# A change to a kernel

A Trainium2 kernel in Tile. Each change is traced through the code before it is run; then its result is given, and at the end why.

## The inputs

From the reference program:

~~~python
D_MODEL = 2048
BATCH = 1
SEQ = 256
DEPTH = 1
DEC_BATCH = 8
DEC_SEQ = 8
PAST_LEN = 2048
PAGE_SIZE = 128
D_MIX = 2 * D_MODEL
GATE_WIDTH = D_MIX // 2
GATE_HEADS = 16
GATE_HEAD_DIM = GATE_WIDTH // GATE_HEADS
CHUNK = 128
SSM_WIDTH = D_MIX - GATE_WIDTH
SSM_HEAD_DIM = 64
SSM_HEADS = SSM_WIDTH // SSM_HEAD_DIM
SSM_GROUPS = 4
SSM_STATE = 128
SSM_CONV = 4
SSM_CHUNK = 128
SSM_CONV_DIM = SSM_WIDTH + 2 * SSM_GROUPS * SSM_STATE
IN_DIM = 2 * GATE_WIDTH + SSM_WIDTH + SSM_CONV_DIM + SSM_HEADS
D_FF = 11 * D_MODEL // 4
FFN_CONV = 3
EPS = 1e-6
kernel_name = "hybrid_chunkmlp_ssd_convffn_step"
_drawn_inputs = setup_inputs
def setup_inputs(seed: int = 0) -> dict:
    key = jax.random.key(seed)
    ks = jax.random.split(key, 32)
    nrm = jax.random.normal
    f32 = jnp.float32
    dt0 = jnp.exp(jax.random.uniform(ks[12], (DEPTH, SSM_HEADS), f32, np.log(1e-3), np.log(1e-1)))
    return {
        "x_prompt": nrm(ks[0], (BATCH, SEQ, D_MODEL), f32),
        "x_sample": nrm(ks[1], (DEC_BATCH, DEC_SEQ, D_MODEL), f32),
        "state_ssm": 0.1 * nrm(ks[2], (DEPTH, DEC_BATCH, SSM_HEADS, SSM_HEAD_DIM, SSM_STATE), f32),
        "state_ssm_conv": nrm(ks[3], (DEPTH, DEC_BATCH, SSM_CONV - 1, SSM_CONV_DIM), f32),
        "state_ffn_conv": nrm(ks[4], (DEPTH, DEC_BATCH, FFN_CONV - 1, 2 * D_FF), f32),
        "norm_mix_pre": 1.0 + 0.1 * nrm(ks[5], (DEPTH, D_MODEL), f32),
        "w_in": nrm(ks[6], (DEPTH, D_MODEL, IN_DIM), f32) * D_MODEL ** -0.5,
        "gate_ln_g": 1.0 + 0.1 * nrm(ks[7], (DEPTH, GATE_WIDTH), f32),
        "gate_ln_b": 0.01 * nrm(ks[8], (DEPTH, GATE_WIDTH), f32),
        "gate_w_s": nrm(ks[9], (DEPTH, GATE_HEADS, CHUNK, CHUNK), f32) * CHUNK ** -0.5,
        "gate_b_s": 1.0 + 0.1 * nrm(ks[10], (DEPTH, GATE_HEADS, CHUNK), f32),
        "ssm_conv_w": nrm(ks[11], (DEPTH, SSM_CONV, SSM_CONV_DIM), f32) * SSM_CONV ** -0.5,
        "ssm_conv_b": 0.01 * nrm(ks[13], (DEPTH, SSM_CONV_DIM), f32),
        "ssm_dt_bias": dt0 + jnp.log(-jnp.expm1(-dt0)),
        "ssm_a_log": jnp.log(jax.random.uniform(ks[14], (DEPTH, SSM_HEADS), f32, 1.0, 16.0)),
        "ssm_d": 1.0 + 0.1 * nrm(ks[15], (DEPTH, SSM_HEADS), f32),
        "ssm_norm_w": 1.0 + 0.1 * nrm(ks[16], (DEPTH, SSM_WIDTH), f32),
        "w_out": nrm(ks[17], (DEPTH, D_MIX, D_MODEL), f32) * D_MIX ** -0.5,
        "norm_mix_post": 1.0 + 0.1 * nrm(ks[18], (DEPTH, D_MODEL), f32),
        "norm_ffn_pre": 1.0 + 0.1 * nrm(ks[19], (DEPTH, D_MODEL), f32),
        "ffn_w_up": nrm(ks[20], (DEPTH, D_MODEL, 2 * D_FF), f32) * D_MODEL ** -0.5,
        "ffn_conv_w": nrm(ks[21], (DEPTH, FFN_CONV, 2 * D_FF), f32) * FFN_CONV ** -0.5,
        "ffn_conv_b": 0.01 * nrm(ks[22], (DEPTH, 2 * D_FF), f32),
        "ffn_w_down": nrm(ks[23], (DEPTH, D_FF, D_MODEL), f32) * D_FF ** -0.5,
        "norm_ffn_post": 1.0 + 0.1 * nrm(ks[24], (DEPTH, D_MODEL), f32),
    }
def setup_inputs(seed=0):
    import zlib
    import numpy as np
    out = dict(_drawn_inputs(seed))
    spreads = {}
    factors = {'gate_ln_b': 5.747, 'ssm_conv_b': 3.861, 'ffn_conv_b': 6.964}
    for name, (base, spread) in spreads.items():
        noise = np.random.default_rng([zlib.crc32(name.encode()), seed]).standard_normal(out[name].shape)
        drawn = base * np.exp(spread * noise) if base else spread * noise
        out[name] = __import__('jax').numpy.asarray(drawn.astype(out[name].dtype))
    for name, factor in factors.items():
        out[name] = (out[name] * factor).astype(out[name].dtype)
    return out
~~~

## The kernel

This version passes the check below. Parts that the changes do not touch are left out, as marked.

~~~python
from contextlib import ExitStack, nullcontext
from itertools import chain, islice, repeat
import concourse.bass as bass
import concourse.tile as tile
from concourse import mybir
from concourse._compat import with_exitstack
from concourse.masks import make_block_diagonal, make_identity, make_lower_triangular, make_upper_triangular
F32 = mybir.dt.float32
F32R = mybir.dt.float32r
I32 = mybir.dt.int32
AF = mybir.ActivationFunctionType
ALU = mybir.AluOpType
PSUM = bass.MemoryType.PSUM
DRAM = bass.MemoryType.DRAM
P = 128
# ... lines 16 to 18 left out
NT = NP + NS
D = 2048
KD = D // P
DFF = 5632
NF = DFF // P
NH = 32
EPS = 1e-6
EARLY = 10
D_COL = 4 * KD + 120 + 8 * NF
U0, V0, Z0, X0, B0, C0, DT0 = 0, 2048, 4096, 6144, 8192, 8704, 9216
@with_exitstack
def hybrid_step(
# ... lines 31 to 33 left out
    x_tok, cols, w_in, gate_ln_g, gate_ln_b, gate_wT, gate_w8, gate_b_s,
    ssm_dt_bias, ssm_a_log, w_out, ffn_w_up, ffn_w_down,
    o_y, o_ssm_p, o_sconv_p, o_fconv_p, o_v_p,
    o_ssm_s, o_sconv_s, o_fconv_s, o_v_s,
):
    nc = tc.nc
    act, dve, pool, pe, sp = nc.scalar, nc.vector, nc.gpsimd, nc.tensor, nc.sync
    w_in, w_out, ffn_w_up, ffn_w_down = w_in[0], w_out[0], ffn_w_up[0], ffn_w_down[0]
    cp = ctx.enter_context(tc.tile_pool(name="cp", bufs=1))
    dr = ctx.enter_context(tc.tile_pool(name="dr", bufs=1, space=DRAM))
    wp = ctx.enter_context(tc.tile_pool(name="wp", bufs=3))
    tp = ctx.enter_context(tc.tile_pool(name="tp", bufs=2))
    mm = ctx.enter_context(tc.tile_pool(name="mm", bufs=4, space=PSUM))
    ms = ctx.enter_context(tc.tile_pool(name="ms", bufs=4, space=PSUM))
    def misc(name):
        return ms.tile([P, 512], F32, tag="ms", name=name)
    ident = cp.tile([P, P], F32, name="ident")
    with tc.high_priority(offset=200000):
        make_identity(nc, ident)
# ... lines 53 to 59 stand in the diff
    later = cp.tile([P, P], F32, name="later")
    bd2 = cp.tile([P, P], F32, name="bd2")
    bsel = cp.tile([P, 4], F32, name="bsel")
# ... lines 63 to 69 stand in the diff
        make_block_diagonal(nc, bd2, TS)
        for r in range(4):
            rs = slice(32 * r, 32 * r + 32)
            pool.tensor_copy(bsel[rs], bd2[rs, rs].rearrange("p (b t) -> p b t", b=4)[:, :, 0])
        for r in range(2):
            rs = slice(64 * r, 64 * r + 64)
            dve.tensor_tensor(out=upper_s[rs], in0=upper[rs, rs], in1=bd2[rs, rs], op=ALU.mult)
        pool.memset(cmask, 1.0)
# ... lines 78 to 85 stand in the diff
    def first():
        return tc.high_priority(offset=200000)
    slab_load = []
    def slab(src):
        n = src.shape[2]
        with tc.high_priority(offset=100000):
            m = n * src.shape[1]
            raw = wp.tile([P, 1024], F32, tag="wraw", name="wraw", bufs=3)
            slab_load.append(sp.dma_start(raw[:, :m].rearrange("p (a n) -> p a n", n=n), src).ins)
            hi = wp.tile([P, 1024], F32R, tag="whi", name="whi", bufs=3)
            act.copy(hi[:, :m], raw[:, :m])
            lo = wp.tile([P, 1024], F32R, tag="wlo", name="wlo", bufs=3)
            dve.tensor_tensor(out=lo[:, :m], in0=raw[:, :m], in1=hi[:, :m].bitcast(F32), op=ALU.subtract)
        def block(k, c):
            o = k * n + c * P
            return hi[:, o:o + P], lo[:, o:o + P]
        return block
    def accumulate(ps, w, xhi, xlo, first, last):
        whi, wlo = w
        pe.matmul(ps, whi, xhi, start=first, stop=False)
        pe.matmul(ps, whi, xlo, start=False, stop=False)
        return pe.matmul(ps, wlo, xhi, start=False, stop=last).ins
    def rows_of(w, k0, nk, c0, n):
        return w[k0 * P:(k0 + nk) * P, c0:c0 + n].rearrange("(k p) n -> p k n", p=P)
    hT = [None, None]
    bg = []
    def tick():
        while bg:
            try:
                next(bg[0])
                return
            except StopIteration:
                bg.pop(0)
# ... lines 119 to 128 stand in the diff
                for k in range(nk):
                    kt = k0 + k
# ... lines 131 to 138 stand in the diff
                cuts.append((k0, 1 if k0 < small else 2))
                k0 += cuts[-1][1]
        cuts += [(k, 4) for k in range(k0, KD, 4)]
        there = None
        for cut in cuts[:ahead] if ready else []:
            there = ready(*cut)
        for i, (k0, nk) in enumerate(cuts):
            with tc.issue_after(there or after) if there or after and i > 1 else nullcontext():
                if ready and i + ahead < len(cuts):
# ... lines 148 to 193 stand in the diff
        pd_last.append(made)
    def rsqrt_of(ss, scale, n, rows=P):
        v = tp.tile([P, n], F32, tag=f"rs_v{n}", name="rs_v")[:rows]
        r = tp.tile([P, n], F32, tag=f"rs_r{n}", name="rs_r", bufs=3)[:rows]
        t = tp.tile([P, n], F32, tag=f"rs_t{n}", name="rs_t")[:rows]
        dve.tensor_scalar(out=v, in0=ss, scalar1=scale, scalar2=EPS, op0=ALU.mult, op1=ALU.add)
        dve.tensor_scalar(out=r.bitcast(I32), in0=v.bitcast(I32), scalar1=-0.5, scalar2=float(0x5F3759DF),
                          op0=ALU.mult, op1=ALU.add)
        for _ in range(3):
            dve.scalar_tensor_tensor(out=t, in0=v, scalar=-0.5, in1=r, op0=ALU.mult, op1=ALU.mult)
            dve.tensor_tensor(out=t, in0=t, in1=r, op=ALU.mult)
            ins = dve.scalar_tensor_tensor(out=r, in0=t, scalar=1.5, in1=r, op0=ALU.add, op1=ALU.mult).ins
        rsqrt_ins.append(ins)
        return r
    rsqrt_ins = []
    def token_sums(*sqs):
        ps = misc("tsum")
        for c, o in enumerate((0, P, NT - P)):
            for i, sq in enumerate(sqs):
                pe.matmul(ps[:, c:c + 1], sq[:, o:o + P], ones[:, 0:1], start=i == 0, stop=i == len(sqs) - 1)
        return ps[:, 0:3]
    def spread(r, out=None):
        ps = misc("spread")
        for c, o in ((2, NT - P), (0, 0), (1, P)):
            pe.transpose(ps[:, o:o + P], r[:, c:c + 1].to_broadcast([P, P]), ident)
        if out is not None:
            act.copy(out, ps[:, :NT])
        return ps[:, :NT]
    def add_square(total, x, begins, adder=pool, place=("sq", 2)):
        if begins:
            act.activation(total, x, AF.Square)
        else:
            sq = tp.tile([P, NT], F32, tag=place[0], name="sq", bufs=place[1])
            act.activation(sq, x, AF.Square)
            adder.tensor_tensor(out=total, in0=total, in1=sq, op=ALU.add)
    dacs_d = dr.tile([NH, NT + NS], F32, name="dacs_d")
    tot_d = dr.tile([NH, NB], F32, name="tot_d")
    hp = ctx.enter_context(tc.tile_pool(name="hp", bufs=1))
    hT[0] = hp.tile([P, KD, NT], F32R, tag="h_hi", name="h_hi")
    hT[1] = hp.tile([P, KD, NT], F32R, tag="h_lo", name="h_lo")
    r1 = hp.tile([P, NT], F32, name="r1")
    acc = hp.tile([P, KD, NT], F32, name="acc_mix")
# ... lines 236 to 238 left out
    prm_at = dict(zip(("norm", "sc", "fw0", "fw1", "fw2", "fb"),
# ... lines 240 to 242 left out
    def params():
        with tc.issue_after(slab_load[-1]):
            sp.dma_start(prm, cols)
            sp.dma_start(sst, sconv)
            sp.dma_start(bias_bc, ssm_dt_bias[0:1, :].broadcast_to([P, NH]))
            sp.dma_start(a_bc, ssm_a_log[0:1, :].broadcast_to([P, NH]))
        there = tp.tile([P, 1], F32, name="r1_there")
        behind_r1.append(pool.tensor_copy(there, r1[:, 0:1]).ins)
    def scaled(ps, func, out):
        ev = tp.tile([P, NT], F32, tag="pv", name="ev", bufs=4)
        with first():
            dve.tensor_tensor(out=ev, in0=ps[:, :NT], in1=r1, op=ALU.mult)
        act.activation(out, ev, func)
    def split(hi, lo, x, scale=None):
        if scale is None:
            act.copy(hi, x)
            dve.tensor_tensor(out=lo, in0=x, in1=hi.bitcast(F32), op=ALU.subtract)
        else:
            act.activation(hi, x, AF.Copy, scale=scale)
            dve.scalar_tensor_tensor(out=lo, in0=x, scalar=scale, in1=hi.bitcast(F32), op0=ALU.mult, op1=ALU.subtract)
    def out_parts(pool_, name):
        return (pool_.tile([P, 4, NT], F32R, tag=f"{name}hi", name=f"{name}hi"),
                pool_.tile([P, 4, NT], F32R, tag=f"{name}lo", name=f"{name}lo"))
# ... lines 266 to 268 left out
    def fourfold(out, x):
        for i in range(2):
            act.copy(out[:, :, i], x[:, :, 32 * i:32 * i + 32].unsqueeze(2).to_broadcast([P, 4, 4, 32]))
        return out.rearrange("p k i q t -> p k (i q t)")
    with ExitStack() as mctx:
# ... lines 274 to 278 left out
        def conv_proj(c0, k0, out):
            def evac(j, ps):
                k = k0 + j
                pad = op.tile([P, LP], F32, tag="pad", name="pad", bufs=4)
                tokp = pad[:, 259:347].rearrange("p (b r) -> p b r", r=11)
                with first():
                    pool.memset(pad[:, 0:3], 0.0)
                    pool.tensor_copy(tokp[:, :, 0:3], sst[:, k])
                with first():
                    dve.tensor_tensor(out=pad[:, 3:259], in0=ps[:, :NP], in1=r1[:, :NP], op=ALU.mult)
                    dve.tensor_tensor(out=tokp[:, :, 3:11], in0=ps[:, NP:NT].rearrange("p (b t) -> p b t", b=NB),
                                      in1=r1[:, NP:].rearrange("p (b t) -> p b t", b=NB), op=ALU.mult)
                t = op.tile([P, LP], F32, tag="cv", name="cv", bufs=2)
                n = 344
                act.activation(t[:, :n], pad[:, 0:n], AF.Identity, scale=col(prm_at["sc"][0] + k), bias=col(prm_at["sc"][1] + k))
                for r in range(1, 4):
                    dve.scalar_tensor_tensor(out=t[:, :n], in0=pad[:, r:r + n], scalar=col(prm_at["sc"][0] + 24 * r + k), in1=t[:, :n],
                                             op0=ALU.mult, op1=ALU.add)
                pool.tensor_copy(sst[:, k], tokp[:, :, 8:11])
                pool.tensor_copy(pts[:, k, :], pad[:, 256:259])
                o = out(j)
# ... lines 300 to 306 stand in the diff
            return xs
        dt = op.tile([P, 5, NH], F32, name="dt")
        nda = op.tile([P, 3, NH], F32, name="nda")
        dec = op.tile([P, 5, NH], F32, name="dec")
        ed = op.tile([P, 4, 4], F32, name="ed")
        tote = op.tile([P, NH, NB], F32, name="tote")
        def steps():
            ps_dt = mm.tile([P, 512], F32, tag="mm", name="ps_dt")
            for s in range(2):
                wb = slab(rows_of(w_in, 8 * s, 8, DT0 - 96, P))
                for k in range(8):
                    kt = 8 * s + k
                    accumulate(ps_dt[:, :NT], wb(k, 0), hT[0][:, kt, :], hT[1][:, kt, :], kt == 0, kt == KD - 1)
            dtf = op.tile([P, NT + NS + 2 * P], F32, tag="dtf", name="dtf", bufs=1)
            dve.tensor_tensor(out=dtf[96:, :NT], in0=ps_dt[96:, :NT], in1=r1[96:], op=ALU.mult)
            pool.tensor_copy(dtf[96:, NT:NT + NS], dtf[96:, NP:NT])
            for i in range(2):
                pool.tensor_copy(dtf[96:, (3 + i) * P:(4 + i) * P].rearrange("p (q t) -> p q t", q=4),
                                 dtf[96:, NP + 32 * i:NP + 32 * i + 32].unsqueeze(1).to_broadcast([32, 4, 32]))
            yield
            ps = misc("dt_ps")
# ... lines 328 to 330 left out
            dve.tensor_tensor(out=dt, in0=ps[:, :H5].rearrange("p (c h) -> p c h", c=5),
                              in1=bias_bc.unsqueeze(1).to_broadcast([P, 5, NH]), op=ALU.add)
            e = op.tile([P, 5, NH], F32, name="sp_e")
            q = dec
            z2 = tp.tile([P, NT], F32, tag="pv", name="sp_z2", bufs=4)[:, :5 * NH].rearrange("p (c h) -> p c h", c=5)
            act.activation(e, dt, AF.Abs)
            act.activation(e, e, AF.Exp, scale=-1.0)
            dve.tensor_scalar(out=q, in0=e, scalar1=2.0, scalar2=None, op0=ALU.add)
# ... lines 339 to 385 left out
            later_s = tp.tile([P, NT], F32, tag="pv", name="later_s", bufs=4)[:NS, :2 * P].rearrange("p (r q t) -> p r q t", r=2, q=4)
            for r in range(2):
                rs = slice(32 * r, 32 * r + 32)
                pool.tensor_tensor(out=later_s[:, r], in0=later[:NS, rs].unsqueeze(1).to_broadcast([NS, 4, 32]),
                                   in1=bd[:, rs].unsqueeze(1).to_broadcast([NS, 4, 32]), op=ALU.mult)
                pe.matmul(ps[:, (3 + r) * NH:(4 + r) * NH], later_s[:, r].rearrange("p q t -> p (q t)"), da[:NS, 2],
                          start=True, stop=True)
            act.activation(dec.rearrange("p c h -> p (c h)"), ps[:, :H5], AF.Exp)
            dve.tensor_tensor(out=dt[:, 3:5], in0=dt[:, 3:5], in1=dec[:, 3:5], op=ALU.mult)
            sp.dma_start(tote, tot_d.unsqueeze(0).broadcast_to([P, NH, NB]))
            act.activation(tote, tote, AF.Exp)
        with tc.tile_pool(name="gp", bufs=1) as gp:
            vt = gp.tile([P, 3, D], F32, name="vt")
            flat = vt.rearrange("p c d -> p (c d)")
            pre = flat[:, :KD]
            xf = flat[:, KD:KD + KD * NT].rearrange("p (k n) -> p k n", n=NT)
            masks()
            held = gp.tile([P, 1], F32, name="held")
            k = 0
            with tc.high_priority(offset=300000):
                for n in (1, 1, 2, 4, 4, 4):
                    cs = slice(KD + NT * k if k else 0, KD + NT * (k + n))
# ... lines 408 to 411 left out
            x_split = []
            def x_ready(k0, nk):
                with tc.high_priority(offset=100000):
                    for kt in range(k0, k0 + nk):
                        x = xf[:, kt, :]
                        x_split.append(act.activation(hT[0][:, kt, :], x, AF.Copy, scale=pre[:, kt:kt + 1]).ins)
                        dve.scalar_tensor_tensor(out=hT[1][:, kt, :], in0=x, scalar=pre[:, kt:kt + 1],
                                                 in1=hT[0][:, kt, :].bitcast(F32), op0=ALU.mult, op1=ALU.subtract)
            ssq = gp.tile([P, 3, 2], F32, name="ssq1")
            pool.memset(ssq, 1.0)
            xp = acc.rearrange("p k n -> p (k n)")[:, :2 * D].rearrange("p (c d) -> p c d", c=2)
# ... lines 423 to 431 stand in the diff
                        act.activation(t, t, AF.Square, accum_out=ssq[at, c, i:i + 1])
                with first():
# ... lines 434 to 453 stand in the diff
                st = gp.tile([P, 4, 6], F32, tag="bn", name="bn", bufs=2)
                for q in range(4):
                    dve.bn_stats(st[:n, q, :], vt[:n, c, 512 * q:512 * q + 512])
                dve.bn_aggr(mv[:n, c, :], st[:n].rearrange("p a b -> p (a b)"))
            lr = rsqrt_of(mv[:, :, 1], 1.0, 3)
            for q in range(4):
                cs = slice(512 * q, 512 * q + 512)
                lg = gp.tile([P, 512], F32, tag="lg", name="lg", bufs=2)
                lb = gp.tile([P, 512], F32, tag="lb", name="lb", bufs=1)
                with tc.issue_after(behind_r1[0]):
                    pool.dma_start(lg, gate_ln_g[0:1, cs].broadcast_to([P, 512]))
                    pool.dma_start(lb, gate_ln_b[0:1, cs].broadcast_to([P, 512]))
                for c, (o, n) in enumerate(TOK):
# ... lines 467 to 470 left out
                    dve.tensor_tensor(out=v, in0=v, in1=lb[:n], op=ALU.add)
            act.dma_start(o_v_p[0, 0].rearrange("t h d -> t (h d)"), vt[:, 1, :])
            act.dma_start(o_v_s[0].rearrange("b t h d -> (b t) (h d)"), vt[:NS, 2, :])
            def gate_up(g):
                uf = gp.tile([P, 4, NT], F32, tag="vf", name="uf", bufs=2)
                project(w_in, U0 + 512 * g, lambda j, ps: scaled(ps, AF.Gelu, uf[:, j, :]))
                return uf
            def gate_mix(g, uf, res):
                wT = gp.tile([P, 4, P], F32, tag="wT", name="wT", bufs=1)
                w8 = gp.tile([NS, 4, TS], F32, tag="w8", name="w8", bufs=1)
                bs = gp.tile([P, 4, P], F32, tag="bs", name="bs", bufs=1)
                with tc.issue_after(behind_r1[0]):
# ... lines 483 to 493 left out
                hi, lo = out_parts(hp, "o")
# ... lines 495 to 501 left out
                    s = tp.tile([P, NT], F32, tag="ev", name="s", bufs=2)
# ... lines 503 to 514 left out
            tasks = steps()
# ... lines 516 to 519 left out
            for g in range(4):
                res = []
# ... lines 522 to 528 left out
            hi, lo = res
        with tc.tile_pool(name="sd", bufs=1) as sd:
# ... lines 531 to 548 left out
            def by_head(ap):
                return ap.rearrange("p (h d) -> p h d", d=64)
            x_of = {0: x0}
            rest = []
            def ssd(g):
                xs = x_of[g]
                h0 = 8 * g
# ... lines 556 to 573 left out
                turned = []
# ... lines 575 to 617 left out
                s1 = sd.tile([P, 512], F32, tag="s1", name="s1", bufs=1)
# ... lines 619 to 630 left out
                def renewed(b0, st, bm):
# ... lines 632 to 634 left out
                    for b in range(2):
                        ps = misc("up_ps")
                        made = pe.matmul(ps, bm[:, (b0 + b) % 4], xsp[:, b0 // 4], start=True, stop=True)
# ... lines 638 to 642 left out
                def renewals():
                    sts = [load_state(0), load_state(2)]
                    yield
                    for b0 in range(0, NB, 2):
# ... lines 647 to 649 left out
                        made = renewed(b0, st, bm)
# ... lines 651 to 675 left out
                made = {}
                def places(hl):
                    return ((NS, P), (NS + P, P), (0, NS)) if hl < 4 else ((0, P), (P, P), (NP, NS))
                def decays(hl):
# ... lines 680 to 687 left out
                    else:
                        cs, cpx = made[hl - 1][1:]
                    m = cs[:, i]
                    for c, (o, n) in enumerate(at):
                        dve.tensor_scalar(out=m[:, o:o + n], in0=m[:, o:o + n], scalar1=nda[:, c, h0 + hl:h0 + hl + 1],
                                          scalar2=0.0, op0=ALU.add, op1=ALU.min)
# ... lines 694 to 696 left out
                    made[hl] = m, cs, cpx
                def products(j):
                    ps = misc("y_ps")
                    pair = [(i, *made[2 * j + i]) for i in range(2)]
                    def both(cols, w, x, **flags):
                        for i, m, _, cpx in pair:
# ... lines 703 to 706 left out
                    c0, c1, sm = (slice(o, o + n) for o, n in places(2 * j))
                    both(slice(0, P), lambda hl: xdt[:, 0, hs(hl)], lambda hl, m, cpx: m[:, c0], start=True, stop=True)
                    both(slice(P, NP), lambda hl: xdt[:, 1, hs(hl)], lambda hl, m, cpx: m[:, c1], start=True, stop=False)
                    both(slice(P, NP), lambda hl: s1[:, hs(hl)], lambda hl, m, cpx: cpx[:, hl % 2, :], start=False, stop=True)
                    both(slice(NP, NT), lambda hl: xdt[:, 2, hs(hl)], lambda hl, m, cpx: m[:, sm], start=True, stop=True)
                    y = xs[:, j, :]
                    dve.scalar_tensor_tensor(out=y, in0=y, scalar=d_col[:, 4 * g + j:4 * g + j + 1], in1=ps[:, :NT],
                                             op0=ALU.mult, op1=ALU.add)
                for j in range(5):
                    for i in range(2):
                        if j < 4:
                            decays(2 * j + i)
                        if j and i == 0:
# ... lines 720 to 728 stand in the diff
                    act.dma_start(o_ssm_p[g], s1)
                    return made.ins
                if g == 3:
                    rest.extend([renewals(), final])
                    next(rest[0])
                else:
# ... lines 735 to 784 stand in the diff
                with tc.issue_after(pd_last[-1]):
                    made = rest[1]()
                with tc.issue_after(made):
                    ps = token_sums(sq2)
                r = rsqrt_of(ps, 1.0 / D, 3)
                behind = rsqrt_ins[-1]
                with tc.issue_after(behind):
                    made = next(rest[0])
                with tc.issue_after(made):
                    r2b = spread(r)
            sq3 = hp.tile([P, NT], F32, tag="ssq", name="sq3")
            xr, added = {}, []
            def load_x(q):
                xr[q] = op.tile([P, 4, NT], F32, tag="xs", name="xr", bufs=2)
                sp.dma_start(xr[q], xT[:, KD + 4 * q * NT:KD + (4 * q + 4) * NT].rearrange("p (k n) -> p k n", n=NT))
            def x1_ready(k0, nk):
                for kt in range(k0, k0 + nk):
                    q, k = kt // 4, kt % 4
                    a = acc[:, kt, :]
                    with first() if kt < 2 else tc.high_priority(offset=100000):
                        dve.scalar_tensor_tensor(out=a, in0=a, scalar=col(prm_at["norm"][0] + kt), in1=r2b, op0=ALU.mult, op1=ALU.mult)
                        added.append((dve if kt < 2 else pool).tensor_tensor(out=a, in0=a, in1=xr[q][:, k, :], op=ALU.add).ins)
                        split(hT[0][:, kt, :], hT[1][:, kt, :], a, col(prm_at["norm"][1] + kt))
                        if k == 3 and q < 2:
                            load_x(q + 2)
# ... lines 810 to 816 stand in the diff
                    add_square((sq3, sq3b)[kt % 2], acc[:, kt, :], kt < 2, (pool, dve)[kt % 2], ("pv", 4))
            with tc.issue_after(behind):
                for _ in rest[0]:
                    pass
    x1 = acc
    with tc.tile_pool(name="fp", bufs=1) as fp:
        r3 = fp.tile([P, NT], F32, name="r3")
        LF = 338
        ptf = fp.tile([P, 2 * NF, 2], F32, name="ptf")
        def ffn_up(g):
# ... lines 827 to 832 left out
            hi = fp.tile([P, 4, NT], F32R, tag="fhi", name="fhi", bufs=2)
            lo = fp.tile([P, 4, NT], F32R, tag="flo", name="flo", bufs=2)
            def evac(half, j, ps):
                k = NF * half + 4 * g + j
                n = 336
                pad = fp.tile([P, LF], F32, tag="pad", name="pad", bufs=5)
                tokp = pad[:, 258:338].rearrange("p (b r) -> p b r", r=10)
                pool.memset(pad[:, 0:2], 0.0)
                pool.tensor_copy(tokp[:, :, 0:2], fst[:, half, j])
                with first():
                    dve.tensor_tensor(out=pad[:, 2:258], in0=ps[:, :NP], in1=r3[:, :NP], op=ALU.mult)
                    dve.tensor_tensor(out=tokp[:, :, 2:10], in0=ps[:, NP:NT].rearrange("p (b t) -> p b t", b=NB),
                                      in1=r3[:, NP:].rearrange("p (b t) -> p b t", b=NB), op=ALU.mult)
                if half == 0:
                    t = gcv[:, j, :]
                else:
                    t = fp.tile([P, LF], F32, tag="ucv", name="ucv", bufs=2)
                act.activation(t[:, :n], pad[:, 0:n], AF.Identity, scale=col(prm_at["fw0"][0] + k), bias=col(prm_at["fb"][0] + k))
                for r in range(1, 3):
                    dve.scalar_tensor_tensor(out=t[:, :n], in0=pad[:, r:r + n], scalar=col(prm_at[f"fw{r}"][0] + k), in1=t[:, :n],
                                             op0=ALU.mult, op1=ALU.add)
                pool.tensor_copy(stg[:, half, j], tokp[:, :, 8:10])
                pool.tensor_copy(ptf[:, k, :], pad[:, 256:258])
                if half == 0:
                    act.activation(t[:, :n], t[:, :n], AF.Gelu_apprx_tanh)
                    return
                gt = gcv[:, j, :]
                a = fp.tile([P, NT], F32, tag="a", name="a", bufs=2)
                dve.tensor_tensor(out=a[:, :NP], in0=t[:, :NP], in1=gt[:, :NP], op=ALU.mult)
                dve.tensor_tensor(out=a[:, NP:].rearrange("p (b t) -> p b t", b=NB),
                                  in0=t[:, 258:338].rearrange("p (b r) -> p b r", r=10)[:, :, 0:TS],
# ... lines 864 to 885 stand in the diff
            for half in range(2):
                k = NF * half + 4 * g
                act.dma_start(o_fconv_s[:, k:k + 4], stg[:, half])
            return hi, lo
        sq4 = fp.tile([P, NT], F32, name="sq4")
        def last(nb):
            a = acc[:, nb, :]
            add_square(sq4, a, nb == 0, pool if nb < KD - 2 else dve)
            act.activation(a, a, AF.Copy, scale=col(prm_at["norm"][2] + nb))
        NG = NF // 4
        nxt = ffn_up(0)
        for g in range(NG):
            hi, lo = nxt
            if g < NG - 1:
                nxt = ffn_up(g + 1)
            if g == 0:
                acc = fp.tile([P, KD, NT], F32, name="acc_ffn")
            chunk_out(ffn_w_down, g, hi, lo, g == 0, last if g == NG - 1 else None)
        act.dma_start(o_fconv_p, ptf)
        r4 = spread(rsqrt_of(token_sums(sq4), 1.0 / D, 3))
        n = 2
        for q in range(KD // n):
            ks = slice(n * q, n * q + n)
            f = acc[:, ks, :]
            dve.tensor_tensor(out=f, in0=f, in1=r4.unsqueeze(1).to_broadcast([P, n, NT]), op=ALU.mult)
            (dve if q in (2, 5, 7) else pool).tensor_tensor(out=f, in0=f, in1=x1[:, ks, :], op=ALU.add)
            (sp, act)[q % 2].dma_start(o_y[:, ks, :], f)
_OUTS = [
    ("y", (P, KD, NT)),
# ... lines 915 to 945 left out
def returned(r):
    import numpy as np
    y = r["out_y"].transpose(2, 1, 0).reshape(NT, D)
    def rows(v):
# ... lines 950 to 957 left out
def kernel(**inputs):
# ... lines 959 to 965 left out
    args = [nc.dram_tensor(name, a.shape, _mybir.dt.from_np(a.dtype), kind="ExternalInput").ap() for name, a in arrays.items()]
    for name, shape in _OUTS:
        args.append(nc.dram_tensor(f"out_{name}", shape, _mybir.dt.float32, kind="ExternalOutput").ap())
# ... lines 969 to 972 left out
~~~

## The check

Each version is built for the chip and then run in the instruction-level simulator with its race detector on. The run must end, and the outputs must be finite and agree with the reference within bounds. A version can fail by a data race, a semaphore race, a deadlock, NaN or inf, wrong values, a read of memory that it has not written, or a refusal by the build. The simulator fills memory that was never written with NaN and refuses most reads of bytes that still belong to an earlier tile. Tile gives a tile its slot at its first write; tiles of one tag take their slots in the order in which the code first writes them, while other ready work may be reordered; a deadlock over slots is found when the kernel is built. The race detector takes semaphore waits and drains, with what follows from them, as order. Queue order serves between TensorE's matmuls and transposes, except in the row-tile case below; on another engine it does not order a compute instruction's write after an earlier compute instruction's read, whatever the distance. It also counts as data races, when nothing orders them, two engines on one PSUM bank and 32-partition quadrant, reads included; two matmuls from different row tiles of one tiling mode into one bank and quadrant; and two Pool instructions in which different Q7 cores both read or both write the same 16 partitions, the cores being counted from each operand's start partition. A wait on an engine's compute instruction covers its earlier compute instructions. Most reads of SBUF or PSUM bytes last written under another tensor's name are refused, padding included.

## Change 1, to the kernel above

~~~diff
--- before.py
+++ after.py
@@ -53,7 +53,7 @@
     ones = cp.tile([P, P], F32, name="ones")
     with tc.high_priority(offset=300000):
         dve.memset(ones, 1.0)
-        ps = ms.tile([P, 512], F32, tag="ms", name="early")
+        ps = misc("early")
         for _ in range(EARLY):
             pe.matmul(ps[:, :P], ones, ones, start=True, stop=True)
     upper = cp.tile([P, P], F32, name="upper")
@@ -63,7 +63,6 @@
     upper_s = cp.tile([P, NS], F32, name="upper_s")
     cmask = cp.tile([P, NB, 32], F32, name="cmask")
     bd = bd2[:NS, :NS]
-    cmask_there = []
     def masks():
         make_upper_triangular(nc, upper, 1.0, diag=True)
         make_lower_triangular(nc, later, 1.0, diag=False)
@@ -78,8 +77,8 @@
         cm4 = cmask.rearrange("p (h b) i -> p h b i", h=2)
         pool.affine_select(out=cm4, in_=cm4, pattern=[[0, 2], [-8, 4], [1, 32]],
                            compare_op=ALU.is_ge, fill=0.0, base=0, channel_multiplier=0)
-        cmask_there.append(pool.affine_select(out=cm4, in_=cm4, pattern=[[0, 2], [8, 4], [-1, 32]],
-                                              compare_op=ALU.is_ge, fill=0.0, base=7, channel_multiplier=0).ins)
+        pool.affine_select(out=cm4, in_=cm4, pattern=[[0, 2], [8, 4], [-1, 32]],
+                           compare_op=ALU.is_ge, fill=0.0, base=7, channel_multiplier=0)
     prm = cp.tile([P, cols.shape[1]], F32, name="prm")
     def col(i):
         return prm[:, i:i + 1]
@@ -119,10 +118,11 @@
     def finish(task):
         while task in bg:
             tick()
-    def project(w, c0, evac, width=512, banks=None, late=None, quiet=False, ready=None, small=0, after=None, ahead=1):
-        where, tag = banks or (mm, "mm")
+    def project(w, c0, evac, width=512, spare=False, late=None, quiet=0, ready=None, small=0, after=None, ahead=1, rate=1, more=None):
         nb = width // P
-        ps = [where.tile([P, 512], F32, tag=tag, name=f"ps_{c0}_{j}") for j in range(nb)]
+        ps = [misc(f"ps_{c0}_{j}") if spare else mm.tile([P, 512], F32, tag="mm", name=f"ps_{c0}_{j}") for j in range(nb)]
+        if more:
+            ps += [misc(f"ps_{c0}_{j}") for j in range(nb, nb + 2)]
         def part(src, k0, nk, js):
             wb = slab(src)
             for c, j in enumerate(js):
@@ -131,8 +131,9 @@
                     accumulate(ps[j][:, :NT], wb(k, c), hT[0][:, kt, :], hT[1][:, kt, :], kt == 0, kt == KD - 1)
                 if kt == KD - 1 and late is None:
                     evac(j, ps[j])
-            if not quiet or k0 < KD - 6:
-                tick()
+            if k0 < KD - quiet:
+                for _ in range(rate):
+                    tick()
         cuts, k0 = [], 0
         if nb == 4:
             while k0 < KD - 4:
@@ -148,46 +149,31 @@
                     there = ready(*cuts[i + ahead])
                 if nk < 4:
                     part(rows_of(w, k0, nk, c0, 512), k0, nk, range(4))
+                    if more and k0 % 4 == 2:
+                        part(rows_of(w, k0 - 2, 4, more, 256), k0 - 2, 4, (4, 5))
                 else:
                     for h in range(nb // 2):
                         part(rows_of(w, k0, 4, c0 + 256 * h, 256), k0, 4, (2 * h, 2 * h + 1))
+                    if more:
+                        part(rows_of(w, k0, 4, more, 256), k0, 4, (4, 5))
         if late is not None:
             late += [(evac, j, ps[j]) for j in range(nb)]
     acc = None
     pd_last = []
-    def chunk_out(w, ck, hi, lo, begins, done=None, scale=None, adder=None, rate=1, spare=False):
-        wait = []
-        rb = None
-        def evac(nb, ps):
+    def chunk_out(w, ck, hi, lo, begins, done=None, rate=1):
+        for nb in range(KD):
+            if nb % 2 == 0:
+                wb = slab(rows_of(w, 4 * ck, 4, P * nb, 256))
+            ps = mm.tile([P, 512], F32, tag="mm", name=f"pd_{ck}_{nb}")
+            for k in range(4):
+                made = accumulate(ps[:, :NT], wb(k, nb % 2), hi[:, k, :], lo[:, k, :], k == 0, k == 3)
             with first():
                 if begins:
                     act.copy(acc[:, nb, :], ps[:, :NT])
-                elif scale is not None:
-                    ev = tp.tile([P, NT], F32, tag="pv", name="sc", bufs=4)
-                    dve.tensor_tensor(out=ev, in0=ps[:, :NT], in1=rb, op=ALU.mult)
-                    adder.tensor_tensor(out=acc[:, nb, :], in0=acc[:, nb, :], in1=ev, op=ALU.add)
                 else:
                     dve.tensor_tensor(out=acc[:, nb, :], in0=acc[:, nb, :], in1=ps[:, :NT], op=ALU.add)
             if done is not None:
                 done(nb)
-        behind = nullcontext()
-        for nb in range(KD):
-            if nb % 2 == 0:
-                with behind:
-                    wb = slab(rows_of(w, 4 * ck, 4, P * nb, 256))
-            where, tag = (ms, "ms") if spare and nb in (4, 5) else (mm, "mm")
-            ps = where.tile([P, 512], F32, tag=tag, name=f"pd_{ck}_{nb}")
-            for k in range(4):
-                made = accumulate(ps[:, :NT], wb(k, nb % 2), hi[:, k, :], lo[:, k, :], k == 0, k == 3)
-            if scale is not None and rb is None:
-                wait.append((nb, ps))
-                rb, behind = next(scale)
-                if rb is not None:
-                    behind = nullcontext()
-                    for x in wait:
-                        evac(*x)
-            else:
-                evac(nb, ps)
             if nb % 2 == 1:
                 for _ in range(rate):
                     tick()
@@ -300,7 +286,7 @@
                 act.activation(o[:, :NP], t[:, :NP], AF.Silu)
                 act.activation(o[:, NP:NT].rearrange("p (b t) -> p b t", b=NB),
                                t[:, 259:347].rearrange("p (b r) -> p b r", r=11)[:, :, 0:TS], AF.Silu)
-            project(w_in, c0, evac, quiet=True)
+            project(w_in, c0, evac, quiet=6)
         def heads_in(g):
             xs = op.tile([P, 4, NT], F32, tag="xs", name="xs", bufs=2)
             conv_proj(X0 + 512 * g, 4 * g, lambda j: xs[:, j, :])
@@ -423,9 +409,10 @@
             by_tok = [(xp[:, c, D // 2 * i:D // 2 * (i + 1)], slice(0, P), slice(P * c, P * c + P), c, i)
                       for c in range(2) for i in range(2)]
             by_tok += [(t.rearrange("p k n -> p (k n)")[64:, :D // 2], slice(64, P), slice(NP, NT), 2, i) for i, t in enumerate((bT, cT))]
-            with tc.issue_after(cmask_there[0]):
-                for t, _, rows, c, i in by_tok:
-                    pool.dma_start(t, x_tok[rows, D // 2 * i:D // 2 * (i + 1)])
+            def load_by_token():
+                with tc.issue_after(x_split[5]):
+                    for t, _, rows, c, i in by_tok:
+                        pool.dma_start(t, x_tok[rows, D // 2 * i:D // 2 * (i + 1)])
             def x_squares():
                 for n, (t, at, _, c, i) in enumerate(by_tok):
                     with tc.high_priority(offset=50000), tc.issue_after(x_split[10 + n]):
@@ -434,20 +421,36 @@
                     ss1 = gp.tile([P, 3], F32, name="ss1")
                     dve.tensor_reduce(out=ss1, in_=ssq, axis=mybir.AxisListType.X, op=ALU.add)
                     return rsqrt_of(ss1, 1.0 / D, 3)
-            for g in range(4):
-                vf = gp.tile([P, 4, NT], F32, tag="vf", name="vf", bufs=2)
-                def evac(j, ps):
-                    if g == 0 and j == 0:
-                        with first():
-                            spread(x_squares(), r1)
-                        params()
-                    scaled(ps, AF.Gelu, vf[:, j, :])
-                project(w_in, V0 + 512 * g, evac, ready=x_ready if g == 0 else None, small=4 if g == 0 else 0, ahead=0 if g == 0 else 1)
+            def turned(g, vf):
                 for c, (o, n) in enumerate(TOK):
                     ps = misc("vt_ps")
                     for j in range(4):
                         pe.transpose(ps[:n, P * j:P * j + P], vf[:, j, o:o + n], ident)
                     act.copy(vt[:n, c, 512 * g:512 * g + 512], ps[:n])
+            vfs = [gp.tile([P, 4, NT], F32, tag="vf", name="vf", bufs=2) for _ in range(2)]
+            late = []
+            project(w_in, V0, lambda j, ps: scaled(ps, AF.Gelu, vfs[0][:, j, :]), ready=x_ready, small=4, ahead=0, late=late)
+            load_by_token()
+            def with_r1():
+                yield
+                with first():
+                    r = x_squares()
+                yield
+                spread(r, r1)
+                params()
+                for ev, j, ps in late:
+                    ev(j, ps)
+            task = with_r1()
+            next(task)
+            bg.append(task)
+            project(w_in, V0 + 512, lambda j, ps: scaled(ps, AF.Gelu, vfs[1][:, j, :]), width=256, spare=True)
+            turned(0, vfs[0])
+            project(w_in, V0 + 768, lambda j, ps: scaled(ps, AF.Gelu, vfs[1][:, 2 + j, :]), width=256)
+            turned(1, vfs[1])
+            for g in range(2, 4):
+                vf = gp.tile([P, 4, NT], F32, tag="vf", name="vf", bufs=2)
+                project(w_in, V0 + 512 * g, lambda j, ps: scaled(ps, AF.Gelu, vf[:, j, :]))
+                turned(g, vf)
             mv = gp.tile([P, 3, 2], F32, name="mv")
             pool.memset(mv, 1.0)
             for c, (o, n) in enumerate(TOK):
@@ -720,9 +723,9 @@
                             products(j - 1)
                         yield
                 x1d = decayed(1, 1)
+                pool.tensor_tensor(out=by_head(s1), in0=by_head(s1),
+                                   in1=dec[:, 2, h0:h0 + 8].unsqueeze(2).to_broadcast([P, 8, 64]), op=ALU.mult)
                 def final():
-                    pool.tensor_tensor(out=by_head(s1), in0=by_head(s1),
-                                       in1=dec[:, 2, h0:h0 + 8].unsqueeze(2).to_broadcast([P, 8, 64]), op=ALU.mult)
                     ps = misc("fin_ps")
                     made = pe.matmul(ps, btok[:, 1, bs], x1d, start=True, stop=True)
                     dve.tensor_tensor(out=s1, in0=s1, in1=ps, op=ALU.add)
@@ -735,50 +738,61 @@
                     yield
                     yield
                     final()
-            def heads_out(g, y):
+            tasks = [ssd(g) for g in range(4)]
+            res = [[] for _ in range(4)]
+            def heads_out(g, rate, later):
                 ssq = hp.tile([P, NT], F32, tag="ssq", name="ssq")
-                hi, lo = out_parts(hp, "o")
+                y = x_of.pop(g)
                 def z_evac(j, ps):
+                    if j == 0:
+                        finish(tasks[g])
                     zs = tp.tile([P, NT], F32, tag="ev", name="zs", bufs=2)
                     with first():
                         scaled(ps, AF.Silu, zs)
                         dve.tensor_tensor(out=y[:, j, :], in0=y[:, j, :], in1=zs, op=ALU.mult)
-                        split(hi[:, j, :], lo[:, j, :], y[:, j, :], col(prm_at["norm"][3] + 4 * g + j))
                         add_square(ssq, y[:, j, :], j == 0, dve)
-                project(w_in, Z0 + 512 * g, z_evac, quiet=True)
+                project(w_in, Z0 + 512 * g, z_evac, quiet=4, rate=rate)
                 def norm():
-                    yield None, nullcontext()
+                    yield from repeat(None, later)
                     with first():
                         r = rsqrt_of(token_sums(ssq), 1.0 / 512, 3)
-                    for _ in range(4 if g == 3 else 2):
-                        yield None, tc.issue_after(rsqrt_ins[-1])
-                    rb = tp.tile([P, NT], F32, tag="pv", name="rb", bufs=4)
-                    spread(r, rb)
-                    yield rb, nullcontext()
-                return hi, lo, norm()
-            tasks = [ssd(g) for g in range(4)]
+                    yield from repeat(None, later)
+                    rb = spread(r)
+                    res[g] += [h[:, KD - 4:] for h in hT] if g == 3 else out_parts(hp, "o")
+                    for j in range(4):
+                        dve.tensor_tensor(out=y[:, j, :], in0=y[:, j, :], in1=rb, op=ALU.mult)
+                        split(res[g][0][:, j, :], res[g][1][:, j, :], y[:, j, :], col(prm_at["norm"][3] + 4 * g + j))
+                task = norm()
+                bg.insert(0, task)
+                return task
+            def heads_in_next(g):
+                x_of[g] = heads_in(g)
+                bg.append(tasks[g])
             bg.append(tasks[0])
-            x_of[1] = heads_in(1)
-            bg.append(tasks[1])
+            heads_in_next(1)
             chunk_out(w_out, 3, hi, lo, False, rate=2)
-            for g in range(4):
-                finish(tasks[g])
-                hi, lo, norm = heads_out(g, x_of.pop(g))
-                if g < 2:
-                    x_of[g + 2] = heads_in(g + 2)
-                    bg.append(tasks[g + 2])
-                if g == 3:
-                    sq2 = hp.tile([P, NT], F32, tag="ssq", name="sq2")
-                def squares(nb):
-                    if nb < KD - 2:
-                        add_square(sq2, acc[:, nb, :], nb == 0)
-                    else:
-                        with first():
-                            add_square(sq2, acc[:, nb, :], nb == 0, dve)
-                if g == 3:
-                    bg.append(chain(repeat(None, 4), islice(rest[0], 2)))
-                chunk_out(w_out, 4 + g, hi, lo, False, squares if g == 3 else None,
-                          scale=norm, adder=dve if g == 3 else pool, spare=g == 3)
+            norm = heads_out(0, 2, 2)
+            heads_in_next(2)
+            finish(norm)
+            chunk_out(w_out, 4, *res[0], False, rate=2)
+            norm = heads_out(1, 2, 2)
+            heads_in_next(3)
+            finish(norm)
+            chunk_out(w_out, 5, *res[1], False, rate=2)
+            norm = heads_out(2, 2, 3)
+            norm3 = heads_out(3, 3, 2)
+            finish(norm)
+            chunk_out(w_out, 6, *res[2], False, rate=2)
+            finish(norm3)
+            sq2 = hp.tile([P, NT], F32, tag="ssq", name="sq2")
+            def squares(nb):
+                if nb < KD - 2:
+                    add_square(sq2, acc[:, nb, :], nb == 0)
+                else:
+                    with first():
+                        add_square(sq2, acc[:, nb, :], nb == 0, dve)
+            bg.append(chain(repeat(None, 4), islice(rest[0], 2)))
+            chunk_out(w_out, 7, *res[3], False, squares)
             act.dma_start(o_sconv_p, pts)
             act.dma_start(o_sconv_s, sst)
             with first():
@@ -810,7 +824,7 @@
             load_x(0)
             load_x(1)
             up0 = []
-            project(ffn_w_up, 0, None, late=up0, ready=x1_ready, after=behind, ahead=1)
+            project(ffn_w_up, 0, None, late=up0, ready=x1_ready, after=behind, ahead=1, more=DFF)
             sq3b = tp.tile([P, NT], F32, tag="pv", name="sq3b", bufs=4)
             with tc.issue_after(added[11]):
                 for kt in range(KD):
@@ -864,22 +878,26 @@
                                   in1=gt[:, 258:338].rearrange("p (b r) -> p b r", r=10)[:, :, 0:TS], op=ALU.mult)
                 split(hi[:, j, :], lo[:, j, :], a)
             if g == 0:
-                late = [(lambda j, ps: evac(0, j, ps), j, ps) for _, j, ps in up0]
-                def norm():
-                    yield
-                    with first():
-                        r = rsqrt_of(token_sums(sq3, sq3b), 1.0 / D, 3)
-                    yield
-                    yield
-                    spread(r, r3)
-                task = norm()
-                next(task)
-                bg.insert(0, task)
-                project(ffn_w_up, DFF, lambda j, ps: evac(1, j, ps), width=256, banks=(ms, "ms"), late=late)
-                finish(task)
-                for ev, j, ps in late:
-                    ev(j, ps)
-                project(ffn_w_up, DFF + 256, lambda j, ps: evac(1, 2 + j, ps), width=256)
+                ps = misc("ps_one")
+                for i in range(2):
+                    wb = slab(rows_of(ffn_w_up, 8 * i, 8, DFF + 256, P))
+                    for k in range(8):
+                        kt = 8 * i + k
+                        accumulate(ps[:, :NT], wb(k, 0), hT[0][:, kt, :], hT[1][:, kt, :], kt == 0, kt == KD - 1)
+                    if i == 0:
+                        with first():
+                            r = rsqrt_of(token_sums(sq3, sq3b), 1.0 / D, 3)
+                spread(r, r3)
+                up0.append((None, 6, ps))
+                for _, j, ps in up0:
+                    evac(j // 4, j % 4, ps)
+                ps = mm.tile([P, 512], F32, tag="mm", name="ps_other")
+                for i in range(2):
+                    wb = slab(rows_of(ffn_w_up, 8 * i, 8, DFF + 384, P))
+                    for k in range(8):
+                        kt = 8 * i + k
+                        accumulate(ps[:, :NT], wb(k, 0), hT[0][:, kt, :], hT[1][:, kt, :], kt == 0, kt == KD - 1)
+                evac(1, 3, ps)
             else:
                 for half in range(2):
                     project(ffn_w_up, DFF * half + 512 * g, lambda j, ps: evac(half, j, ps))
~~~

### Trace

1. The hunks, in order.
 - Early tile: now `misc("early")`, same pool, shape and tag.
 - `cmask_there` removed, with the Pool instruction it recorded.
 - `project`: `banks` gone; `spare`, `rate` and `more` added; `quiet` becomes a number. `more` takes two extra `ms` tiles.
 - `chunk_out`: the scaled, deferred path removed.
 - `heads_in` projects: `quiet=6`.
 - By-token loads: moved into `load_by_token()`, behind `x_split[5]`.
 - V groups: group 0 is evacuated late by `with_r1`, group 1 is split into two width-256 projects.
 - `s1` scaling moved out of `final`.
 - `heads_out`: normalises `y` before `split`; group 3's result goes into `hT[..][:, KD - 4:]`.
 - `project(ffn_w_up, 0, ...)`: gets `more=DFF`.
 - `ffn_up(0)`: replaced by evacuation from `up0` and two single-block loops.

2. Early tile and masks. `misc` is defined above `ones` and returns the same tile. The removed list served only the by-token `issue_after`; the second `affine_select` itself stays. These close.

3. By-token loads. Does the move lose a needed order? `load_by_token()` runs after `project(..., ready=x_ready, ...)`, so `x_split` has 16 entries and index 5 exists; `x_squares` uses indices 10 to 15. `x_split[5]` is a ScalarE instruction and the loads are on Pool, so the edge may bind nothing. Data order comes from the tiles instead: `act.activation(t, t, AF.Square, ...)` reads what the loads wrote, and the loads are traced first.

4. `with_r1`. The first project holds four `mm` banks, because `late` blocks evacuation. The task is advanced to its first yield and put on `bg`. The width-256 spare project has cuts (0,4), (4,4), (8,4), (12,4), hence four ticks. Tick 1 runs `x_squares`, tick 2 runs `spread(r, r1)`, `params()` and the four late evacuations. The spare project's own evacuation comes in the part with k0 = 12, after both, so `r1` is written. `ms` holds two project banks and one spread, three of four. `vfs[0]` is first written at tick 2 and `vfs[1]` at k0 = 12, matching two slots. No cycle here.

5. `heads_out` and the generators. Could `x_of.pop(g)` come before `ssd(g)` has run `xs = x_of[g]`? Task 0 starts in `heads_in_next(1)`. The tick that pops a finished task goes on to `next(bg[0])`, so finishing task g starts task g+1 if it is already queued; otherwise later ticks start it. Tasks 1, 2 and 3 are each started before their pop.

6. Slot of `xs`, two buffers. `heads_in(2)` writes a third tile. Its parts have k0 = 0, 2, 4, 6, 8, 10, 12, 12, and `k0 < KD - 6` gives five ticks. With `later` = 2, `norm` needs two yields, the sums, two yields, then the rest: it ends on the fifth tick, at k0 = 8, before the evacuation writes the new `xs`. For g = 2, `later` = 3 takes seven ticks, against 18 from `heads_out(3, 3, 2)`. `ssq` follows the same order: norm 2's sums come at its fourth tick, before the next `z_evac`.

7. `res`. `ohi` and `olo` have one buffer each. Chunk 3 is traced before norm 0 writes, chunk 4 before norm 1, chunk 5 before norm 2. Group 3 writes `hT[:, 12:16]`, [P, 4, 320] F32R, after the last Z project has been traced; `chunk_out(w_out, 7, ...)` reads it before `x1_ready` rewrites it. Tracked accesses order these. `rb` is now PSUM, the only PSUM tensor input of its VectorE operation, which the Trainium skill's PSUM page permits (at most one).

8. `s1`. The Pool multiply is traced after the `j` loop, hence after `products(3)` has read `s1`; the `tensor_tensor` in `final` follows it. Closes.

9. `more=DFF`, the matmul side. `nb = width // P` is 4. `ps` has four `mm` tiles, then `ps += [misc(...) for j in range(nb, nb + 2)]` adds indices 4 and 5. Trips: k0 = 2 runs `part(rows_of(w, 0, 4, more, 256), 0, 4, (4, 5))`; k0 = 6 covers 4 to 7; k0 = 10 covers 8 to 11; k0 = 12 covers 12 to 15. Start at kt = 0, stop at kt = 15: both accumulations are complete and ordered behind `x1_ready`.

10. Is `ms` short there? `r2b`, ps[4] and ps[5] hold three banks, leaving one for the renewals' `up_ps`. After `x1_ready`, `r2b` is released; ps[4], ps[5], `ps_one` and the sums make four at most, and the spread can take the sums' bank once `rsqrt_of` has read it. No cycle shows.

11. Who evacuates ps[4] and ps[5]? Inside `part` the evacuation is guarded by `late is None`, and here `late=up0`. At the end stands the unchanged `late += [(evac, j, ps[j]) for j in range(nb)]`. Nothing printed changes `nb`; it is still 4. So `up0` receives j = 0, 1, 2, 3 only.

12. The consumer: `up0.append((None, 6, ps))`, then `for _, j, ps in up0: evac(j // 4, j % 4, ps)`. Trips: evac(0,0), evac(0,1), evac(0,2), evac(0,3), then evac(1,2). The later loop adds `evac(1, 3, ps)`. evac(1,0) and evac(1,1) are never called. The sums in ps[4] and ps[5] have no reader.

13. What those calls would have written: `split(hi[:, j, :], lo[:, j, :], a)` for j = 0 and 1, `stg[:, 1, 0:2]`, and `ptf[:, 44]` and `ptf[:, 45]`. Another writer? `hi` and `lo` are `fhi`/`flo` tiles of this `ffn_up` call, first generation, and the printed writer of their columns is `evac` with half = 1. For `stg` the write is `pool.tensor_copy(stg[:, half, j], ...)`.

14. Readers. In `ffn_up(0)` itself, `act.dma_start(o_fconv_s[:, k:k + 4], stg[:, half])` with half = 1 takes all four j. `chunk_out(ffn_w_down, 0, hi, lo, True, ...)` reads `hi[:, k, :]` and `lo[:, k, :]` for k = 0 first. At the end `act.dma_start(o_fconv_p, ptf)` reads all 88 columns. The `fp` pool opens after `op`, `sd` and the other mix pools close, so such bytes are either unwritten or belong to an earlier tile. Neither read depends on the schedule.

15. Weighing. Slots, generator starts and the `hT` reuse all hold. The missing half-1 evacuations for j = 0 and 1 are certain on every schedule, and the first thing they meet is a read of `stg` or `hi` bytes that no instruction wrote under that name. NaN downstream would be the secondary form. The forecast is a refused read of unwritten or stale memory.

Verdict before the run: it reads memory that it has not written, or goes out of bounds (chance of passing: 4 in 100).

### Result

The version read memory that it had not written, or went out of bounds.

~~~text
RuntimeError: Attempt to read data for sbuf tensor stg_9580 (id: 1064) accessed memory that's potentially conflicting with
  - bT_112 (line 261, id: 22)
~~~

## Trying a fix

Steps 11 to 14 already found it: with `more=DFF`, `late += [(evac, j, ps[j]) for j in range(nb)]` omits banks 4 and 5. The message's `stg_9580` (id 1064) is step 14's `stg`, read where `bT_112` (id 22) still owns bytes. The repair must queue every bank of `ps`.

~~~diff
--- before.py
+++ after.py
@@ -158,5 +158,5 @@
                         part(rows_of(w, k0, 4, more, 256), k0, 4, (4, 5))
         if late is not None:
-            late += [(evac, j, ps[j]) for j in range(nb)]
+            late += [(evac, j, bank) for j, bank in enumerate(ps)]
     acc = None
     pd_last = []
~~~

`up0` then holds j = 0 to 5, and with the appended 6 and the final call all eight evacuations run, half 0 before half 1. Without `more` the list is unchanged. The risk is `ms`: ps[4] and ps[5] now stay held until `r3` is written. With `ps_one` and the sums that makes four, and the spread takes the sums' bank once they are read. The renewals come earlier and release theirs, so no cycle shows; a second hidden fault is possible. Chance of passing: 88 in 100.

The patched version passed the check.

The run confirms that this line set off the refusal; it was in the simulator, not on a chip. The patch cures the fault: all eight evacuations of `ffn_up(0)` are now called, and nothing of the change is given up. It adds no order beyond what the new reads need. The other printed `late` call passes no `more`, so its list stays four. The run reports no deadlock over `ms`, as forecast.

## Why change 1 failed

The rule is the check's own: most reads of SBUF or PSUM bytes last written under another tensor's name are refused, this read of `stg` among them. Before the change `ps` had exactly `nb` entries in each `project`, so a list built from `range(nb)` was complete, and `DFF` was projected by calls with their own count. A chip would be harmed by the code's own arithmetic (not run): it would store leftover bytes in `o_fconv_s` and `o_fconv_p` and feed them to the down projection.

The trace in hindsight. The forecast was right. Steps 11 and 12 decided it, and step 14 named the read that was refused. Its counts hold: `ptf` columns 44 and 45 of 88, five ticks in `heads_in(2)`, 18 in `heads_out(3, 3, 2)`. Step 1 is false in one phrase: the Pool instruction that `cmask_there` recorded is not removed, and step 2 states rightly that the second `affine_select` stays. Step 14 rests on the left-out allocation of `stg`, which the message bears out. Step 15 left `stg` or `hi` open; the message settles it for `stg`. The doubts closed in steps 3 to 10 concern lines that also stand in the patched version, so its pass supports them in the simulator.

To carry over. When a change lengthens a list of accumulators beyond the count that sized it, check each later loop over the old count, and list the consumer's calls against every column that a later instruction reads.
